# A change to a kernel

A Trainium2 kernel in raw Bass. Each change is traced through the code before it is run; then its result is given, and at the end why.

## The inputs

From the reference program:

~~~python
D_MODEL = 1024
BATCH = 1
SEQ = 256
DEPTH = 2
GRID_W = 64
MEM_LEN = 256
HEAD_DIM = 64
Q_BLOCK = 128
ROPE_THETA = 10000.0
LN_EPS = 1e-5
RMS_EPS = 1e-6
NA_HEADS = 4
NA_ROWS = 8
NA_COLS = 16
GQA_HEADS = 8
GQA_KV_HEADS = 2
GQA_GROUP = GQA_HEADS // GQA_KV_HEADS
MLA_HEADS = 4
MLA_Q_RANK = 256
MLA_KV_RANK = 128
MLA_NOPE = 64
MLA_ROPE = 32
MLA_V = 64
N_BRANCH = 3
A_WIDTH = NA_HEADS * HEAD_DIM
B_WIDTH = GQA_HEADS * HEAD_DIM
C_WIDTH = MLA_HEADS * MLA_V
IN_SPLITS = (A_WIDTH, A_WIDTH, A_WIDTH,
             B_WIDTH, GQA_KV_HEADS * HEAD_DIM, GQA_KV_HEADS * HEAD_DIM,
             MLA_Q_RANK, MLA_KV_RANK, MLA_ROPE,
             N_BRANCH * D_MODEL)
IN_COLS = sum(IN_SPLITS)
MEM_HEADS = 4
MEM_HEAD_DIM = D_MODEL // MEM_HEADS
D_FF = ((8 * D_MODEL // 3 + 127) // 128) * 128
N_EXPERTS = 8
TOP_K = 2
N_DENSE = (DEPTH + 1) // 2
N_MOE = DEPTH // 2
ALPHA = (2 * DEPTH) ** 0.25
BETA = (8 * DEPTH) ** -0.25
ATT_HEADS = D_MODEL // HEAD_DIM
MAX_REACH = 2048
def setup_inputs(seed=0):
    out = dict(first_inputs(seed))
    for name, value in second_inputs(seed + 1).items():
        if name != "x":
            out[name + "_2"] = value
    return out
def setup_inputs(seed=0):
    import zlib
    import numpy as np
    out = dict(_drawn_inputs(seed))
    spreads = {}
    factors = {'na_rpb': 2.83,
     'gqa_q_norm': 8.0,
     'gqa_k_norm': 8.0,
     'mla_q_norm': 4.377,
     'mla_kv_norm': 3.814,
     'ssm_a_re_2': 200.0,
     'ssm_glu_b_2': 8.0,
     'ssm_a_im_2': 30.76,
     'ssm_log_dt_2': 34.648,
     'ssm_b_re_2': 42.792,
     'ssm_b_im_2': 42.856,
     'ssm_c_re_2': 43.44,
     'ssm_c_im_2': 42.568}
    for name, (base, spread) in spreads.items():
        noise = np.random.default_rng([zlib.crc32(name.encode()), seed]).standard_normal(out[name].shape)
        drawn = base * np.exp(spread * noise) if base else spread * noise
        out[name] = jnp.asarray(drawn.astype(out[name].dtype))
    for name, factor in factors.items():
        out[name] = (out[name] * factor).astype(out[name].dtype)
    return out
~~~

## The kernel

This version passes the check below. Parts that the changes do not touch are left out, as marked.

~~~python
import itertools
from contextlib import ExitStack, contextmanager
import numpy as np
import concourse.bass as bass
from concourse import mybir
ALU = mybir.AluOpType
ACT = mybir.ActivationFunctionType
F32 = mybir.dt.float32
U32 = mybir.dt.uint32
AX = mybir.AxisListType
P = 128
T = 256
NT = T // P
D = 1024
KD = D // P
DEPTH = 2
GRID_W = 64
# ... lines 18 to 21 left out
NA_HEADS, NA_COLS = 4, 16
# ... lines 23 to 28 left out
N_EXPERTS = 8
# ... lines 30 to 33 left out
Z_WIDTHS = [512, 512, 416, 512] + [512] * 6
# ... lines 35 to 52 left out
SLOT = 4096
NSLOT, ALL_SLOTS = 6, 5
HID_CHUNKS = D_FF // 256
DOWN_GROUPS = [3, 3, 3, 3, 2, 2, 2, 2, 2]
QUAD = 32
N_GROUPS, GROUP, PASSES = 2, 4, 3
LIGHT, FEW = 2 * QUAD, 3 * QUAD
SLOTS, PUT_BLOCKS = 2 * P + 2 * QUAD, 4
PASS_SLOT = (0, 2 * P, P)
PASS_HID = (0, 512, 256)
HID_ROW = 640
KEY = 8
# ... lines 65 to 71 stand in the diff
PUT_CHUNK = HID_CHUNKS - 1
SUM_CHUNKS = (1, 3, 5, 7)
# ... lines 74 to 77 left out
C_TIME, C_IOTA8 = 736, 992
C_UPPER = 1000
C_END = 1128
def few_steps(g, passes):
    return LAST_DOWN if (g, passes) == (1, (2,)) else FEW_DOWN
def few_slot(first, i):
    return (first + FEW_FIRST + i) % NSLOT
# ... lines 85 to 96 left out
class Line:
    def __init__(self, eng, sems):
        self.eng, self.sems = eng, sems
        self.seen, self.reg, self.per = {}, None, {}
    def value(self, name, count):
# ... lines 102 to 104 left out
    def at(self, name, count):
        return self.sems(name), self.value(name, count)
    def next(self, name, k=1):
        self.seen[name] = self.seen.get(name, 0) + k
        return self.at(name, self.seen[name])
    def passed(self, name, k=1):
        self.seen[name] = self.seen.get(name, 0) + k
    @contextmanager
    def loop(self, n, per):
        before = dict(self.seen)
# ... lines 115 to 125 left out
    def __init__(self, name, n, views, filled="banks_filled", uses=0):
        self.name, self.n, self.views, self.filled = name, n, views, filled
        self.next, self.uses = 0, [uses] * n
# ... lines 129 to 131 left out
def program(nc, d, out, stop=None):
    ctx = ExitStack()
    with ctx:
        def sb(name, shape, dt=F32):
            return ctx.enter_context(nc.sbuf_tensor(name, shape, dt))
        sem_table = {}
        def sems(name):
            if name not in sem_table:
                sem_table[name] = ctx.enter_context(nc.semaphore(name))
            return sem_table[name]
        weights = sb("weights", [P, NSLOT, SLOT])
        h = sb("h", [P, NT, D])
        hT = sb("hT", [P, KD, T])
        big_flat = sb("big", [P, NT * EVEN_IN])
# ... lines 146 to 151 left out
        const = sb("const", [P, C_END])
# ... lines 153 to 158 left out
        smax = sb("smax", [P, 2, NT])
# ... lines 160 to 168 left out
        chosen = sb("chosen", [P, NT, N_EXPERTS])
        place = sb("place", [P, NT, N_EXPERTS + 1])
        most = sb("most", [P, 1])
        count_key = sb("count_key", [P, N_EXPERTS])
        ranked = sb("ranked", [P, N_EXPERTS])
        order_i = sb("order_i", [P, N_EXPERTS], U32)
        over_second = sb("over_second", [P, NT, N_EXPERTS])
        order_f = sb("order_f", [P, N_EXPERTS])
        rank_place = sb("rank_place", [P, NT, N_EXPERTS])
# ... lines 178 to 188 stand in the diff
        ssm_cols = sb("ssm_cols", [P, 2, 4])
        e_min = sb("e_min", [P, 2, 2, NT])
# ... lines 191 to 248 left out
        by_rank = head_gain[:, 128:192].rearrange("p (r e) -> p r e", e=N_EXPERTS)
# ... lines 250 to 297 left out
        do_sums = [quarters(v) for v in (hT_flat, big_flat[:, 2048:4096])]
        y_out = big_flat[:, 0:2048].rearrange("p (t n) -> p t n", t=NT)
# ... lines 300 to 305 stand in the diff
        bank_mem = [ctx.enter_context(nc.psum_tensor(f"bank{i}", [P, 512], F32)) for i in range(4)]
        pairs = Banks("pair", 2, pair_mem)
# ... lines 308 to 310 left out
        jobs, tiles_used = {}, [0]
# ... lines 312 to 316 left out
        first_moe_tile = first_ffn_tile + HID_CHUNKS + len(FEW_DOWN) + len(Z_WIDTHS) + 2 + 3 + 2 + 8
# ... lines 318 to 333 left out
        def _(pe):
            L = Line(pe, sems)
            filled = {"banks_filled": 0, "all_filled": 0}
            few_tiles, few_taken = [0], [0] * NSLOT
# ... lines 338 to 392 left out
            def next_tile():
# ... lines 394 to 396 left out
                pe.wait_ge(*L.at(f"slot{s}_landed", 16 * (n // NSLOT + 1)))
                return s
            def few_fill(loads=1):
# ... lines 400 to 403 left out
                pe.wait_ge(*L.at(f"few{s}_landed", 16 * few_taken[s]))
# ... lines 405 to 410 left out
            def all_tile():
# ... lines 412 to 414 left out
                pe.wait_ge(*L.at(f"all{s}_landed", 16 * (n // ALL_SLOTS + 1)))
# ... lines 416 to 437 left out
            def entry(name, tname, src, widths, ready, in_halves=False):
                ahead, tiles, rows = {}, {}, set()
# ... lines 440 to 652 left out
            def projected(l, branch, first, nk, ready):
                s = next_tile()
                pe.wait_ge(*emptied((("m", l), "value", ready - 1)))
                def column(k, i):
                    if (k, i) == (nk - 1, 0):
                        pe.wait_ge(*emptied((("m", l), "value", ready)))
# ... lines 659 to 803 left out
            def cross(l):
# ... lines 805 to 820 left out
                seven_products(("qT", l, 0), hT_half, mem_sums, mem_tile_sums[1], first=True,
                               second=lambda: pe.wait_ge(*emptied((("hT", "mem", l), KD - 2))))
# ... lines 823 to 903 left out
            def first_accumulators(name):
                first = begin(pairs, (name, "A"), late=True)
# ... lines 906 to 908 left out
            def other_accumulators(name):
                second = begin(pairs, (name, "B"), late=True)
# ... lines 911 to 916 left out
            def seven_rows(name, rows, sums, tokens_of, ready, each_row, last_sum=None):
                early, later = begin(pairs, (name, "A"), late=True), begin(pairs, (name, "B"), late=True)
# ... lines 919 to 948 left out
            def dense_down(name):
                pe.wait_ge(*emptied((name, "up", HID_CHUNKS - 2)))
                outs = first_accumulators((name, "down"))
                slots = []
# ... lines 953 to 976 left out
                for i in (1, 2, 6, 5, 3, 7, 4):
                    for j, r in rest:
# ... lines 979 to 983 left out
                        if i == 4 and r == FEW_DOWN[j] // 2 - 1 and j < len(FEW_DOWN) - 1:
                            ins.then_inc(sems(f"slot{slots[j]}_used"), 1)
# ... lines 986 to 1047 left out
            def quad_columns(q, j):
                at = PASS_SLOT[q] + QUAD * (j % 2 if q == 1 else j)
                return slice(at, at + QUAD)
# ... lines 1051 to 1068 stand in the diff
            def few_up_pass(g, c, q, o, pair):
                for k in range(KD):
                    if c == 0 and q == 0:
                        pe.wait_ge(*emptied(("few_T", g, k)))
                    for j in range(4):
                        tile = up_rows(pair[owner(q, j)], k)
# ... lines 1075 to 1080 left out
            def few_down_pass(q, k0, nk, outs, pair, first_half=None):
                for i in range(1 if q == 1 else 2):
                    for k in range(nk):
                        for j in range(4):
# ... lines 1085 to 1089 left out
                            cols = quad_columns(q, j)
# ... lines 1091 to 1096 left out
            def few_pass(q, steps, pair, name=None):
                (a, _), (b, _) = pair
                for last, j, ins in steps:
                    if last and a != b and (q, j) in ((1, 2), (2, 1)):
                        ins.then_inc(sems(f"few{a}_used"), 1)
# ... lines 1102 to 1105 left out
                if q and name:
                    slot_owed[0] = f"few{b}_used"
                elif q:
                    ins.then_inc(sems(f"few{b}_used"), 1)
            def few_up(g, c):
                early = g == 0 and c < EARLY
                if early:
                    pair, light = early_chunk(c)
                else:
                    pair = few_pair()
# ... lines 1116 to 1124 stand in the diff
                    name = ("few_up", g, c, q)
                    o = begin(banks, name, late=True)
                    few_pass(q, few_up_pass(g, c, q, o, pair), pair, name)
# ... lines 1128 to 1143 left out
            def few_down(g, passes):
# ... lines 1145 to 1149 left out
                for n, nk in enumerate(few_steps(g, passes)):
                    final = k0 + nk == KF
                    pe.wait_ge(*L.at("hidden_turned", HID_CHUNKS * g + (k0 + nk + 1) // 2))
                    for q in passes:
                        if q != 1:
                            pair = few_pair(shared=nk * D < SLOT)
# ... lines 1156 to 1196 left out
            def loop_experts(n, per, body):
# ... lines 1198 to 1203 left out
                for ring, b in ((all_pairs, before[1]), (all_banks, before[2])):
                    for i in range(ring.n):
                        step = ring.uses[i] - b[i]
# ... lines 1207 to 1214 left out
            def moe():
# ... lines 1216 to 1237 left out
                with pe.Else():
# ... lines 1239 to 1247 left out
                    for s in range(NSLOT):
                        pe.sem_inc(sems(f"few{s}_used"), few_uses(tiles_used[0], s))
# ... lines 1250 to 1443 left out
            def odd():
# ... lines 1445 to 1466 left out
                for c in range(2):
                    both, third = begin(pairs, ("do", c), late=True), begin(banks, ("do", c, "third"), late=True)
                    first, second, last = both[:, 0, :], both[:, 1, :], begin(banks, ("do", c, "last"), late=True)
# ... lines 1470 to 1475 left out
                    slots = []
# ... lines 1477 to 1503 left out
                    else:
                        for i in (1, 2, 6, 5, 3, 7, 4):
                            for half in range(2):
# ... lines 1507 to 1511 left out
                                if i == 4 and half == 0:
                                    ins.then_inc(sems(f"slot{slots[half]}_used"), 1)
# ... lines 1514 to 1526 left out
            def filled(name):
                return L.at(jobs[name][0].filled, jobs[name][2])
# ... lines 1529 to 1535 left out
        def bc(ap, axis, shape):
            return ap.unsqueeze(axis).to_broadcast(shape)
        @block.vector
        def _(ve):
# ... lines 1540 to 1542 left out
            def link(ins):
                ins.then_inc(sems("vector_step"), 1)
                ve.wait_ge(*L.next("vector_step"))
# ... lines 1546 to 1567 left out
            def norm_slot():
                s = norms[0] % 2
                norms[0] += 1
                ve.wait_ge(*L.next(f"norm_par{s}_landed", 16))
# ... lines 1572 to 1601 left out
            def layer_norm():
                for t in range(NT):
                    ve.wait_ge(*L.next(f"x{t}_landed", 16))
# ... lines 1605 to 1649 left out
            def mixer(l):
# ... lines 1651 to 1674 left out
                for t in range(NT):
                    ve.tensor_copy(k_doubled[:, t, :].rearrange("p (g c w) -> p g c w", g=GQA_KV, w=HD),
                                   bc(zb[:, t, GQA_HEADS:GQA_HEADS + GQA_KV, :], 2, [P, GQA_KV, 2, HD]))                      .then_inc(sems("k_doubled"), 1)
# ... lines 1678 to 1684 left out
                ve.tensor_copy(pe_doubled.rearrange("p t (c w) -> p t c w", w=ROPE_C),
                               bc(k_rope[:, :, :], 2, [P, NT, 4, ROPE_C])).then_inc(sems("pe_doubled"), 1)
# ... lines 1687 to 1720 left out
                def gate_weights(x):
                    n = wo_tile - 9 + x
                    ve.wait_ge(*L.at(f"slot{n % NSLOT}_landed", 16 * (n // NSLOT + 1)))
# ... lines 1724 to 1821 left out
                for i in range(PAIRS + 2):
                    if i < PAIRS:
# ... lines 1824 to 1826 left out
                        if i < PAIRS_A:
                            for hh in range(2):
                                ve.wait_ge(*L.next(f"bias{hh}_landed", 16))
# ... lines 1830 to 1872 left out
            def weight_sums(n, sums, i):
# ... lines 1874 to 1876 left out
                if i == 0:
                    ve.wait_ge(*L.at(f"slot{ls}_landed", 16 * ln))
                    ve.wait_ge(*L.at(f"slot{rs}_landed", 16 * rn))
# ... lines 1880 to 1887 left out
            def cross(l):
# ... lines 1889 to 1895 left out
                def ahead(i):
# ... lines 1897 to 1932 left out
                store((name, "value", 0), 0)
# ... lines 1934 to 1936 left out
                for m in range(1, MEM_HEADS):
                    store((name, "value", m), m)
# ... lines 1939 to 1945 stand in the diff
                o, free = bank(("router", 1))
                ve.tensor_copy(logit[:, :, :], o[:, 0, 0:NT * 8].rearrange("p (t n) -> p t n", t=NT)).then_inc(free, 1)
# ... lines 1948 to 1951 left out
                for t in range(NT):
                    ins = ve.tensor_scalar(over_second[:, t, :], logit[:, t, :], top[:, t, 1:2], None, ALU.is_ge)
# ... lines 1954 to 1959 left out
                iota8 = const[:, C_IOTA8:C_IOTA8 + 8]
                ve.wait_ge(*filled(("counts",)))
                o, free = bank(("counts",))
                ve.scalar_tensor_tensor(count_key[:, :], o[:, 0:8], float(KEY), iota8, ALU.mult, ALU.subtract).then_inc(free, 1)
# ... lines 1964 to 1979 stand in the diff
                ve.memset(gate[:, :, 8:9], 0.0)
                link(ve.tensor_scalar(most[:, :], ranked[:, 4:5], float(KEY * (FEW - LIGHT)), ranked[:, 0:1], ALU.add, ALU.max))
                ve.tensor_copy(most_i, most[:, :]).then_inc(sems("count_ready"), 1)
                ve.wait_ge(*L.next("chosen_ready"))
                ve.wait_ge(*filled(("places",)))
                o, free = bank(("places",))
                ve.tensor_tensor(place[:, :, 0:8], o[:, 0:16].rearrange("p (t n) -> p t n", t=NT), chosen[:, :, :],
                                 ALU.mult).then_inc(free, 1)
                link(ve.tensor_copy(order_f[:, :], order_i[:, :]))
                link(ve.tensor_tensor(by_rank[:, :, :], bc(order_f[:, :], 2, [P, 8, 8]), bc(iota8, 1, [P, 8, 8]), ALU.is_equal))
                ve.wait_ge(*emptied(("places",)))
                ranked_columns(place, rank_place)
                ve.wait_ge(*L.next("count_ready"))
            def ranked_columns(src, dst):
                for t in range(NT):
                    ins = ve.tensor_tensor(by_token[:, t, :, :], by_rank[:, :, :], bc(src[:, t, 0:8], 1, [P, 8, 8]), ALU.mult)
                link(ins)
                link(ve.tensor_reduce(dst[:, :, :], by_token[:, :, :, :], AX.X, ALU.add))
            def gates():
# ... lines 1999 to 2002 left out
                iota8 = const[:, C_IOTA8:C_IOTA8 + 8]
                for t in range(NT):
                    ve.tensor_scalar(tmp8[:, t, :], iota8, top_f[:, t, 0:1], rstd[:, t, 3:4], ALU.is_equal, ALU.mult)
                    ins = ve.tensor_scalar(gate[:, t, 0:8], iota8, top_f[:, t, 1:2], rstd[:, t, 4:5],
                                           ALU.is_equal, ALU.mult)
                link(ins)
                link(ve.tensor_tensor(gate[:, :, 0:8], gate[:, :, 0:8], tmp8[:, :, :], ALU.add))
# ... lines 2010 to 2016 stand in the diff
                                         bc(const[:, C_TIME + 1:C_TIME + 1 + LIGHT], 1, [P, 2, LIGHT]),
                                         bc(at[:, x, :], 2, [P, 2, LIGHT]), ALU.is_equal)
                    ve.tensor_tensor(third.rearrange("p (y n) -> p y n", y=2),
                                     bc(const[:, C_TIME + 1 + LIGHT:C_TIME + 1 + FEW], 1, [P, 2, QUAD]),
                                     bc(at[:, 0, :], 2, [P, 2, QUAD]), ALU.is_equal).then_inc(sems("picks_ready"), 1)
# ... lines 2022 to 2028 stand in the diff
                    third = pick[:, t, 2 * P:SLOTS].rearrange("p (y n) -> p y n", y=2)
                    for copy_of in range(2):
                        own = 2 * P + (P + LIGHT) * copy_of
                        other = 2 * P + LIGHT + LIGHT * copy_of
                        o = gated[g][:, t, own:own + LIGHT].rearrange("p (y n) -> p y n", y=2)
                        ve.memset(gated[g][:, t, other:other + LIGHT], 0.0)
                        ins = ve.tensor_tensor(o, third, bc(at[:, 0, :], 2, [P, 2, QUAD]), ALU.mult)
                ins.then_inc(sems("gated_ready"), 1)
                L.passed("gated_ready")
            def few_turned(c, q):
                for j in range(4):
                    rows = slice(QUAD * j, QUAD * j + QUAD)
                    for r in range(4):
                        if q == 1:
                            cols = slice(PASS_HID[q] + QUAD * r, PASS_HID[q] + QUAD * r + QUAD)
# ... lines 2044 to 2106 left out
            def moe(row):
# ... lines 2108 to 2110 left out
                route()
                picks(0)
                gates()
                for k in range(KD):
                    few_gathered(0, k)
                gated_picks(0)
                link(ve.tensor_scalar(h[:, :, :], h[:, :, :], ALPHA, None, ALU.mult))
                largest = ve.value_load(most_i[0:1, 0:1], min_val=0, max_val=2 * KEY * T)
                start = dict(L.seen)
                with ve.If(largest > KEY * FEW):
# ... lines 2121 to 2123 left out
                    with L.loop(N_EXPERTS, PER_EXPERT) as ex:
                        ffn_body(("ffn", 1), bass.ds(ex, 1))
# ... lines 2126 to 2171 left out
            def sums_of_tile(at, bufs, done="sums_ready"):
                s, landed = at
                ve.wait_ge(*L.at(f"slot{s}_landed", 16 * landed))
# ... lines 2175 to 2234 left out
            def sums_of_down(j):
                s, landed = ffn_tile(HID_CHUNKS + j)
                ve.wait_ge(*L.at(f"slot{s}_landed", 16 * landed))
# ... lines 2238 to 2275 left out
            def rows_added_in_turn(name, par, alpha, halves=False):
                k5, k1 = d_kept
                early, early_free = bank((name, "A"))
# ... lines 2279 to 2295 left out
                add(0, 1, early[:, 1, :]).then_inc(early_free, 1)
# ... lines 2297 to 2309 left out
            def rows_added(name, par, alpha=1.0):
# ... lines 2311 to 2319 left out
                first, second = bank((name, "A"))[0], bank((name, "B"))[0]
# ... lines 2321 to 2541 left out
            def odd():
# ... lines 2543 to 2546 left out
                def ahead(c):
# ... lines 2548 to 2666 left out
        def _(act):
# ... lines 2668 to 2748 left out
            def rows_kept_in_turn(name):
                for label, dest, o in ((1, d_kept[1], bank((name, "B"))[0][:, 0, :]),
                                       (5, d_kept[0], bank((name, "A"))[0][:, 1, :])):
                    act.wait_ge(*filled((name, label)))
                    act.activation(dest, o, ACT.Copy).then_inc(sems("rows_kept"), 1)
# ... lines 2754 to 2771 left out
            def mixer(l):
# ... lines 2773 to 2843 left out
                for i in range(PAIRS + 1):
                    gate_work_ahead(i)
                    if i < PAIRS:
# ... lines 2847 to 2851 left out
                        for hh in range(2):
                            for t in range(NT):
                                p = m_prob[i % 2][:, hh, t, :]
                                low, total = e_min[:, i % 2, hh, t:t + 1], e_sum[:, i % 2, hh, t:t + 1]
# ... lines 2856 to 2862 left out
                    if i:
                        act.wait_ge(*filled((name, "probT", i - 1)))
                        if i >= 2:
                            act.wait_ge(*filled((name, "value", i - 2)))
# ... lines 2867 to 2870 left out
            def ssm_params():
# ... lines 2872 to 2875 left out
                act.wait_ge(*L.next("ssm_re"))
                act.activation(rho, re, ACT.Exp)
# ... lines 2878 to 2896 stand in the diff
            act.wait_ge(*L.at("biases_set", 1))
            act.activation(rsum[:, 0, 0:1], bias_values[:, 0:1], ACT.Sqrt)
# ... lines 2899 to 2911 left out
            for l in range(DEPTH):
# ... lines 2913 to 2919 left out
                if on(f"mem{l}"):
# ... lines 2921 to 2929 left out
                    rows_kept_in_turn(("xo", l))
                    rows(("hT", "ffn", l))
                if on(f"ffn{l}"):
# ... lines 2933 to 2935 left out
                        ssm_params()
                        rows(("hT", "mix", 1))
# ... lines 2938 to 2944 stand in the diff
                            with L.loop(N_EXPERTS, PER_EXPERT):
                                ffn_body(("ffn", l))
# ... lines 2947 to 3074 left out
        def _(gp):
            L = Line(gp, sems)
            filled, bank, emptied = consumer(L)
# ... lines 3078 to 3091 stand in the diff
                elif n >= 2:
                    gp.wait_ge(*L.at("rows_embedded", 1))
                    gp.wait_ge(*L.at("normed", NT * (n - 1) + (n == 8)))
                gp.dma_start(norm_par[:, n % 2, :, :].rearrange("p a n -> p (a n)"),
                             d["norms"][n:n + 1, :].to_broadcast([P, 2 * D])).then_inc(sems(f"norm_par{n % 2}_landed"), 16)
            gp.wait_ge(*L.next("const_landed", 16))
            gp.dma_start(router_w[:, :, :], d["router"].rearrange("p (k n) -> p k n", n=N_EXPERTS))\
# ... lines 3099 to 3101 left out
            for l in range(DEPTH):
                if on(f"mix{l}"):
# ... lines 3104 to 3110 left out
                    for m in range(PAIRS_A):
                        if m or l:
                            gp.wait_ge(*emptied((("m", l - (m == 0)), "score", (m - 1) % PAIRS_A)))
                        for hh in range(2):
                            gp.dma_start(bias[:, hh, :, :], d["bias"][l, 2 * m + hh].rearrange("p (t k) -> p t k", t=NT))\
                              .then_inc(sems(f"bias{hh}_landed"), 16)
# ... lines 3117 to 3121 left out
                    if l == 0:
                        norm_params(3)
# ... lines 3124 to 3130 stand in the diff
                gp.wait_ge(*L.at("normed", NT * 6 + 1))
                gp.dma_start(att[:, 2048:4096], d["ssm_w"]).then_inc(sems("ssm_w_landed"), 16)
# ... lines 3133 to 3137 left out
                def stepped(ins):
                    ins.then_inc(sems("pool_step"), 1)
                    gp.wait_ge(*L.next("pool_step"))
# ... lines 3141 to 3156 left out
                for b in range(SSM_TILES // 2):
# ... lines 3158 to 3162 left out
                    gp.tensor_tensor(tb, S, scanned[:, 0, :, :], ALU.mult).then_inc(sems("pool_step"), 1)
                    gp.wait_ge(*L.next("pool_step"))
# ... lines 3165 to 3174 left out
        def _(sp):
            L = Line(sp, sems)
# ... lines 3177 to 3179 left out
            def load(src, width):
# ... lines 3181 to 3183 left out
                if s in lent:
                    sp.wait_ge(*L.at(f"few{s}_used", lent.pop(s)))
                into(s, i // NSLOT, src, width)
            def load_all(i, src, width):
                s = i % ALL_SLOTS
                sp.wait_ge(*L.at(f"all{s}_used", i // ALL_SLOTS + 1))
                sp.dma_start(weights[:, s, 0:width], src).then_inc(sems(f"all{s}_landed"), 16)
            def into(s, before, src, width):
                if before:
                    sp.wait_ge(*L.at(f"slot{s}_used", before))
                sp.dma_start(weights[:, s, 0:width], src).then_inc(sems(f"slot{s}_landed"), 16)
# ... lines 3195 to 3197 left out
            def expert(up, down, groups):
                for c in range(HID_CHUNKS):
                    yield up[:, c * 4096:(c + 1) * 4096], 4096
                k0 = 0
                for nk in groups:
                    yield down[:, k0 * 1024:(k0 + nk) * 1024], nk * 1024
# ... lines 3204 to 3216 stand in the diff
            def up_of(e, c):
                return d["moe_up"][bass.ds(e, 1)].rearrange("e p n -> p (e n)")[:, c * SLOT:(c + 1) * SLOT]
# ... lines 3219 to 3255 stand in the diff
                    for passes in DOWN_TURNS[g]:
                        steps = few_steps(g, passes)
                        parts += [("moe_down", D * sum(steps[:n]), D * nk, pair) for n, nk in enumerate(steps)
                                  for pair in range(2) if 2 * pair in passes]
                    for name, at, width, pair in parts:
                        for x in (2 * pair, 2 * pair + 1):
                            if name == "moe_up" and (at == 0 if g else at == EARLY * SLOT and x % 2 == 0):
                                mine[x] = few_ranked(mine[x])
                            src = d[name][bass.ds(mine[x], 1)].rearrange("e p n -> p (e n)")[:, at:at + width]
                            s = few_slot(first, fill)
                            into = SLOT // 2 if width < SLOT and x % 2 else 0
                            if into == 0:
                                sp.wait_ge(*L.at(f"few{s}_used", taken[s]))
                            sp.dma_start(weights[:, s, into:into + width], src).then_inc(sems(f"few{s}_landed"), 16)
# ... lines 3270 to 3276 stand in the diff
            token_row(0)
            sp.dma_start(const[:, C_ID:C_ID + P], d["const"][:, C_ID:C_ID + P]).then_inc(sems("ident_landed"), 16)
            sp.dma_start(weights[:, 0, 0:half], d["w_in"][0][:, 0:half]).then_inc(sems("half_tile_landed"), 16)
            sp.dma_start(first_columns[:, :, :], d["first_columns"].rearrange("p (c k) -> p c k", c=2))\
              .then_inc(sems("columns_landed"), 16)
            token_row(1)
            sp.dma_start(weights[:, 0, half:2 * half], d["w_in"][0][:, half:2 * half]).then_inc(sems("slot0_landed"), 16)
            n[0] += 1
            for l in range(DEPTH):
                if on(f"mix{l}"):
                    parts = weight_tiles(KD, Z_WIDTHS, KD)
                    for c, _, nk, w, off in parts[:4]:
                        if (l, c) != (0, 0):
                            load(d["w_in"][l][:, off:off + nk * w], nk * w)
                        if (l, c) == (0, 1):
                            sp.dma_start(const[:, P:C_END], d["const"][:, P:C_END]).then_inc(sems("const_landed"), 16)
# ... lines 3293 to 3306 left out
                if on(f"ffn{l}"):
# ... lines 3308 to 3310 left out
                    else:
                        first = n[0]
                        assert first == first_moe_tile
                        loaded_ahead()
                        sp.wait_ge(*L.next("order_ready"))
                        loads = few_loads(first)
                        ahead = [next(loads) for _ in range(FEW_AHEAD)]
# ... lines 3318 to 3326 stand in the diff
                                for i, (src, width) in enumerate(expert(up, down, DOWN_GROUPS)):
                                    load_all(i, src, width)
                        with sp.Else():
                            for _ in loads:
                                pass
                        lent.update((s, few_uses(first, s)) for s in range(NSLOT))
# ... lines 3333 to 3349 left out
            for t, a, z in parts:
                sp.wait_ge(*L.next("rows_done"))
                sp.dma_start(rows[:, t, a:z], h[:, t, a:z]).then_inc(sems("out_stored"), 16)
            sp.wait_ge(sems("out_stored"), 16 * len(parts))
# ... lines 3354 to 3356 left out
    out, at = np.empty((P, k // P * n), w.dtype), 0
# ... lines 3358 to 3366 left out
def _window_index():
    rows = T // GRID_W
    r, c = np.arange(T) // GRID_W, np.arange(T) % GRID_W
    first = np.clip(c - NA_COLS // 2, 0, GRID_W - NA_COLS)
# ... lines 3371 to 3386 left out
    for at, rot in ((C_COSB, HD), (C_COSC, ROPE_C)):
# ... lines 3388 to 3486 left out
~~~

## The check

Each version is built for the chip and then run in the instruction-level simulator with its race detector on. The run must end, and the outputs must be finite and agree with the reference within bounds. A version can fail by a data race, a semaphore race, a deadlock, NaN or inf, wrong values, a read of memory that it has not written, or a refusal by the build. The simulator fills memory that was never written with NaN and refuses most reads of bytes that still belong to an earlier tile. The race detector takes semaphore waits and drains, with what follows from them, as order. Queue order serves between TensorE's matmuls and transposes, except in the row-tile case below; on another engine it does not order a compute instruction's write after an earlier compute instruction's read, whatever the distance. It also counts as data races, when nothing orders them, two engines on one PSUM bank and 32-partition quadrant, reads included; two matmuls from different row tiles of one tiling mode into one bank and quadrant; and two Pool instructions in which different Q7 cores both read or both write the same 16 partitions, the cores being counted from each operand's start partition. A wait on an engine's compute instruction covers its earlier compute instructions. Most reads of SBUF or PSUM bytes last written under another tensor's name are refused, padding included.

## Change 1, to the kernel above

~~~diff
--- before.py
+++ after.py
@@ -65,7 +65,8 @@
 FEW_DOWN = [4, 4, 4, 4, 4, 2]
 LAST_DOWN = [4, 4, 4, 4, 2, 2, 2]
 EARLY, EARLY_FILLS, EARLY_AT = 2, 6, 2048
-FIRST_FILLS, LOADED_FILLS = ((0, 1), (4, 5)), (2, 3)
+PAIR_FILLS = ((0, 1), (2, 3), (4, 5))
+RANKS = (slice(0, 4, 3), slice(1, 3))
 FEW_FILLS = N_GROUPS * (GROUP * (HID_CHUNKS + len(FEW_DOWN) - 1) + 2) - EARLY
 FEW_FIRST = -FEW_FILLS % NSLOT
 FEW_AHEAD = GROUP
@@ -178,11 +179,12 @@
         rank_gate = sb("rank_gate", [P, NT, N_EXPERTS])
         bias_values = sb("bias_values", [P, 3])
         gate_tokens = sb("gate_tokens", [P, 1024])
-        moe_i = sb("moe_i", [P, 4], mybir.dt.int32)
-        most_i, where_i, other_i = moe_i[:, 0:1], moe_i[:, 1:3], moe_i[:, 3:4]
+        moe_i = sb("moe_i", [P, 8], mybir.dt.int32)
+        most_i, other_at, first_at, other_i = moe_i[:, 0:1], moe_i[:, 1:3], moe_i[:, 3:5], moe_i[:, 5:7]
         class_key, first_bonus = gate[:, 0, 0:N_EXPERTS], gate[:, 1, 0:N_EXPERTS]
         early_parts = [[bias[:, :, :, :].rearrange("p b t n -> p (b t n)"), gate_tokens[:, :],
                         norm_par[:, 0, :, :].rearrange("p a n -> p (a n)")], [big_flat[:, EARLY_AT:EARLY_AT + SLOT]]]
+        early_parts.append([big_flat[:, 0:2048], big_flat[:, 6144:8192]])
         early_rows = [[part[:, at:at + 512] for part in parts for at in range(0, part.shape[1], 512)] for parts in early_parts]
         ssm_par = sb("ssm_par", [P, 3, SSM_TILES])
         ssm_s = sb("ssm_s", [P, 16, SSM_TILES])
@@ -300,6 +302,9 @@
         ssm_v = [ssm_s[:, i, :] for i in range(16)]
         def e_queries(t):
             return (0, P) if t == 0 else (P, P + T)
+        def pair_slots(slots, cols):
+            low, step = min(slots), abs(slots[1] - slots[0])
+            return weights[:, low:low + step + 1:step, cols]
         def table(col, n):
             return const[:, col:col + NT * n].rearrange("p (t n) -> p t n", t=NT)
         pair_mem = [ctx.enter_context(nc.psum_tensor(f"pair{i}", [P, NT, 512], F32)) for i in range(2)]
@@ -1051,18 +1056,16 @@
             def owner(q, j):
                 return j % 2 if q == 1 else j // 2
             def early_chunk(c):
-                fills = [few_slot(tiles_used[0], n) for n in FIRST_FILLS[c]]
+                slots = [[few_slot(tiles_used[0], n) for n in fills] for fills in PAIR_FILLS]
+                if c == 0:
+                    pe.wait_ge(*L.next("early_copied", 2))
+                    pe.wait_ge(*L.at("other0_landed", 32))
+                    few_tiles[0] += EARLY_FILLS
+                    return [[(a, 0), (b, 0)] for a, b in zip(slots[0], slots[1])]
                 pe.wait_ge(*L.next("early_copied"))
-                pe.wait_ge(*L.at(f"other{c}_landed", 16))
-                if c == 0:
-                    second = [few_slot(tiles_used[0], n) for n in LOADED_FILLS]
-                    pe.wait_ge(*L.at(f"few{second[0]}_landed", 16))
-                    for s in second:
-                        few_taken[s] += 1
-                    few_tiles[0] += EARLY_FILLS
-                    return [[(a, 0), (b, 0)] for a, b in zip(fills, second)]
+                pe.wait_ge(*L.at("other1_landed", 16))
                 pe.wait_ge(*L.at("second0_landed", 16 * len(early_parts[0])))
-                return [[(a, 0), (None, early_rows[i])] for i, a in enumerate(fills)]
+                return [[(a, 0), (None, early_rows[i])] for i, a in enumerate(slots[2])]
             def up_rows(place, k):
                 s, at = place
                 return at[k] if s is None else weights[:, s, at + 512 * k:at + 512 * k + 512]
@@ -1116,9 +1119,7 @@
                 for q in range(PASSES):
                     if q == 2 and early:
                         pair = light
-                        if c == 0:
-                            pe.wait_ge(*L.at(f"few{light[1][0]}_landed", 16))
-                        else:
+                        if c:
                             pe.wait_ge(*L.at("second1_landed", 16))
                     elif q == 2:
                         pair = few_pair()
@@ -1939,7 +1940,7 @@
                 rows_added_in_turn(("xo", l), norm_slot(), ALPHA, True)
             def route():
                 ve.memset(ones, 1.0)
-                link(ve.tensor_scalar(first_bonus, const[:, C_IOTA8:C_IOTA8 + 8], 0.0, 0.5, ALU.is_equal, ALU.mult))
+                link(ve.tensor_scalar(first_bonus, const[:, C_IOTA8:C_IOTA8 + 8], 1.0, -0.5, ALU.is_equal, ALU.mult))
                 ve.scalar_tensor_tensor(first_bonus, const[:, C_IOTA8:C_IOTA8 + 8], -1.0 / 16, first_bonus,
                                         ALU.mult, ALU.add)
                 ve.wait_ge(*filled(("router", 1)))
@@ -1964,16 +1965,18 @@
                 ve.wait_ge(*emptied(("counts",)))
                 link(ve.max(ranked[:, :], count_key[:, :]))
                 link(ve.scalar_tensor_tensor(class_key, count_key[:, :], ranked[:, 3:4], first_bonus, ALU.is_ge, ALU.add))
-                link(ve.max(order_f[:, :], class_key))
+                ve.max(order_f[:, :], class_key).then_inc(sems("classes_sorted"), 1)
+                ve.wait_ge(*L.next("classes_sorted"))
                 ve.max_index(order_i[:, :], order_f[:, :], class_key).then_inc(sems("order_ready"), 1)
+                ve.wait_ge(*L.next("order_ready"))
+                ve.tensor_tensor(other_i, order_i[:, 0:4:3], order_i[:, 4:8:3], ALU.add).then_inc(sems("order_ready"), 1)
+                L.passed("order_ready")
                 for t in range(NT):
                     ve.tensor_scalar(tmp8[:, t, :], iota8, top_f[:, t, 0:1], None, ALU.is_equal)
                     ins = ve.tensor_scalar(chosen[:, t, :], iota8, top_f[:, t, 1:2], None, ALU.is_equal)
                 link(ins)
                 ve.tensor_tensor(chosen[:, :, :], chosen[:, :, :], tmp8[:, :, :], ALU.add)\
                   .then_inc(sems("chosen_ready"), 1)
-                ve.wait_ge(*L.next("order_ready"))
-                ve.tensor_tensor(other_i, order_i[:, 0:1], order_i[:, 4:5], ALU.add).then_inc(sems("other_ready"), 1)
                 ve.tensor_tensor(rstd[:, :, 0], top[:, :, 1], top[:, :, 0], ALU.subtract)\
                   .then_inc(sems("top_gap"), 1)
                 ve.memset(place[:, :, :], -1.0)
@@ -2010,7 +2013,7 @@
                 ranked_columns(gate, rank_gate)
             def picks(g):
                 for t in range(NT):
-                    at = rank_place[:, t, :].rearrange("p (x g y) -> p g x y", x=2, g=2)[:, g, :, :]
+                    at = rank_place[:, t, :].rearrange("p (x y) -> p x y", x=2)[:, :, RANKS[g]]
                     first, third = pick[:, t, 0:2 * P], pick[:, t, 2 * P:SLOTS]
                     for x in range(2):
                         ve.tensor_tensor(first[:, x * P:(x + 1) * P].rearrange("p (y n) -> p y n", y=2),
@@ -2022,7 +2025,7 @@
                 ve.wait_ge(*L.next("picks_ready", NT))
             def gated_picks(g):
                 for t in range(NT):
-                    at = rank_gate[:, t, :].rearrange("p (x g y) -> p g x y", x=2, g=2)[:, g, :, :]
+                    at = rank_gate[:, t, :].rearrange("p (x y) -> p x y", x=2)[:, :, RANKS[g]]
                     for x in range(2):
                         a, o = [v[:, t, x * P:(x + 1) * P].rearrange("p (y n) -> p y n", y=2) for v in (pick, gated[g])]
                         ve.tensor_tensor(o, a, bc(at[:, x, :], 2, [P, 2, LIGHT]), ALU.mult)
@@ -2878,19 +2881,20 @@
                 act.wait_ge(*L.next("ssm_phase"))
                 act.activation(sn, tau, ACT.Sin, scale=TURN)
                 act.activation(cs, x, ACT.Sin, scale=TURN).then_inc(sems("ssm_lam"), 1)
-            def first_expert_copied():
+            def early_tiles_copied():
                 act.wait_ge(*L.next("where_ready"))
-                role = act.value_load(where_i[0:1, 1:2], min_val=0, max_val=1)
-                for c in range(EARLY):
-                    act.wait_ge(*L.at(f"early{c}_landed", 16 * len(early_parts[c])))
-                    slots = [few_slot(first_moe_tile, n) for n in FIRST_FILLS[c]]
-                    assert slots[1] == slots[0] + 1
+                role = [act.value_load(first_at[0:1, e:e + 1], min_val=0, max_val=1) for e in range(2)]
+                act.wait_ge(*L.at("early0_landed", 16 * len(early_parts[0])))
+                for x, pair, e in ((0, 0, 0), (2, 1, 1), (1, 2, 0)):
+                    if x == 2:
+                        act.wait_ge(*L.at("early1_landed", 16 * (len(early_parts[1]) + len(early_parts[2]))))
+                    slots = [few_slot(first_moe_tile, n) for n in PAIR_FILLS[pair]]
                     for s in slots:
                         act.wait_ge(*L.at(f"slot{s}_used", sum(j % NSLOT == s for j in range(first_moe_tile))))
                     at = 0
-                    for part in early_parts[c]:
+                    for part in early_parts[x]:
                         n = part.shape[1]
-                        dest = weights[:, slots[0]:slots[0] + 2, at:at + n][:, bass.ds(role, 1), :]
+                        dest = pair_slots(slots, slice(at, at + n))[:, bass.ds(role[e], 1), :]
                         ins = act.activation(dest.rearrange("p s n -> p (s n)"), part, ACT.Copy)
                         at += n
                     ins.then_inc(sems("early_copied"), 1)
@@ -2938,7 +2942,7 @@
                     else:
                         act.wait_ge(*L.next("top_gap"))
                         act.activation(rstd[:, :, 1], rstd[:, :, 0], ACT.Exp).then_inc(sems("second_exp"), 1)
-                        first_expert_copied()
+                        early_tiles_copied()
                         act.wait_ge(*L.next("count_ready"))
                         largest = act.value_load(most_i[0:1, 0:1], min_val=0, max_val=2 * KEY * T)
                         with act.If(largest > KEY * FEW):
@@ -3078,14 +3082,12 @@
             gp.memset(bias_values[:, 0:1], ROUND)
             gp.memset(bias_values[:, 2:3], RMS_EPS)
             gp.memset(bias_values[:, 1:2], TURN / 4).then_inc(sems("biases_set"), 1)
-            def first_expert_role():
-                gp.wait_ge(*L.next("order_ready"))
-                gp.tensor_copy(smax[:, 0, 0:1], order_i[:, 0:1]).then_inc(sems("pool_step"), 1)
-                gp.wait_ge(*L.next("pool_step"))
-                gp.tensor_scalar(smax[:, 1, 0:1], smax[:, 0, 0:1], 0.0, None, ALU.is_equal)
-                gp.tensor_scalar(smax[:, 1, 1:2], smax[:, 0, 0:1], 0.0, None, ALU.is_gt).then_inc(sems("pool_step"), 1)
-                gp.wait_ge(*L.next("pool_step"))
-                gp.tensor_copy(where_i, smax[:, 1, :]).then_inc(sems("where_ready"), 1)
+            def first_experts_places():
+                gp.wait_ge(*L.next("classes_sorted"))
+                gp.tensor_scalar(other_at[:, 0:1], order_f[:, 0:1], 0.95, None, ALU.is_ge)
+                gp.tensor_scalar(other_at[:, 1:2], order_f[:, 3:4], 0.5, None, ALU.is_ge)
+                gp.tensor_scalar(first_at[:, 0:1], order_f[:, 0:1], 0.95, None, ALU.is_lt)
+                gp.tensor_scalar(first_at[:, 1:2], order_f[:, 3:4], 0.5, None, ALU.is_lt).then_inc(sems("where_ready"), 1)
             def norm_params(n):
                 if n >= 10:
                     gp.wait_ge(*L.at("row_summed", NT))
@@ -3124,7 +3126,7 @@
                 if on(f"ffn{l}"):
                     norm_params(7 if l else 4)
                     if l:
-                        first_expert_role()
+                        first_experts_places()
                         gp.wait_ge(*filled(("few_up", 0, EARLY - 1, PASSES - 1)))
                         norm_params(6)
             if on("even"):
@@ -3204,13 +3206,13 @@
                     k0 += nk
             def loaded_ahead():
                 sp.wait_ge(*L.at("normed", NT * 5))
-                for c in range(EARLY):
-                    if c == 1:
-                        sp.wait_ge(*filled((("xo", 1), 5)))
+                for x, (e, c) in enumerate(((0, 0), (0, 1), (1, 0))):
+                    if x:
+                        sp.wait_ge(*filled((("xo", 1), 5 if x == 1 else 6)))
                     at = c * SLOT
-                    for part in early_parts[c]:
+                    for part in early_parts[x]:
                         n = part.shape[1]
-                        sp.dma_start(part, d["moe_up"][0][:, at:at + n]).then_inc(sems(f"early{c}_landed"), 16)
+                        sp.dma_start(part, d["moe_up"][e][:, at:at + n]).then_inc(sems(f"early{min(x, 1)}_landed"), 16)
                         at += n
             def few_ranked(i):
                 return sp.value_load(order_i[0:1, i:i + 1], min_val=0, max_val=N_EXPERTS - 1)
@@ -3219,37 +3221,34 @@
             def slot_free(s, first):
                 sp.wait_ge(*L.at(f"slot{s}_used", sum(j % NSLOT == s for j in range(first))))
             def few_early(first, mine):
-                for i in range(2):
-                    s = few_slot(first, LOADED_FILLS[i])
-                    mine[2 * i + 1] = few_ranked(2 * i * 2 + 1)
-                    slot_free(s, first)
-                    sp.dma_start(weights[:, s, :], up_of(mine[2 * i + 1], 0)).then_inc(sems(f"few{s}_landed"), 16)
-                    yield f"few{s}_landed"
-                    if i == 0:
-                        sp.wait_ge(*L.next("other_ready"))
-                        other = sp.value_load(other_i[0:1, 0:1], min_val=0, max_val=N_EXPERTS - 1)
-                        sp.wait_ge(*L.next("where_ready"))
-                        role = sp.value_load(where_i[0:1, 0:1], min_val=0, max_val=1)
-                    slots = [few_slot(first, n) for n in FIRST_FILLS[i]]
+                sp.wait_ge(*L.next("order_ready"))
+                sp.wait_ge(*L.next("where_ready"))
+                other, role = [None] * 2, [None] * 2
+                for x, (pair, e, c) in enumerate(((0, 0, 0), (1, 1, 0), (2, 0, 1))):
+                    if x < 2:
+                        other[e] = sp.value_load(other_i[0:1, e:e + 1], min_val=e, max_val=e + N_EXPERTS - 1) - e
+                        role[e] = sp.value_load(other_at[0:1, e:e + 1], min_val=0, max_val=1)
+                    slots = [few_slot(first, n) for n in PAIR_FILLS[pair]]
                     for s in slots:
                         slot_free(s, first)
-                    dest = weights[:, slots[0]:slots[0] + 2, :][:, bass.ds(role, 1), :].rearrange("p s n -> p (s n)")
-                    sp.dma_start(dest, up_of(other, i)).then_inc(sems(f"other{i}_landed"), 16)
-                    yield f"other{i}_landed"
+                    dest = pair_slots(slots, slice(0, SLOT))[:, bass.ds(role[e], 1), :].rearrange("p s n -> p (s n)")
+                    sp.dma_start(dest, up_of(other[e], c)).then_inc(sems(f"other{c}_landed"), 16)
+                    yield f"other{c}_landed", 16 if c else 32
                 for i in range(2):
-                    sp.wait_ge(*L.next("early_copied"))
+                    mine[2 * i + 1] = few_ranked(mine[2 * i + 1])
+                    sp.wait_ge(*L.next("early_copied", 2 * i + 1 - i))
                     at = SLOT
                     for part in early_parts[i]:
                         n = part.shape[1]
                         src = d["moe_up"][bass.ds(mine[2 * i + 1], 1)].rearrange("e p n -> p (e n)")[:, at:at + n]
                         sp.dma_start(part, src).then_inc(sems(f"second{i}_landed"), 16)
                         at += n
-                    yield f"second{i}_landed"
+                    yield f"second{i}_landed", 16 * len(early_parts[i])
             def few_loads(first):
                 taken = [int(any(few_slot(first, n) == s for n in range(EARLY_FILLS))) for s in range(NSLOT)]
                 fill = EARLY_FILLS
                 for g in range(N_GROUPS):
-                    mine = [2 * g, 2 * g + 1, 4 + 2 * g, 5 + 2 * g]
+                    mine = [x + y for x in (0, 4) for y in range(4)[RANKS[g]]]
                     if g == 0:
                         yield from few_early(first, mine)
                     parts = [("moe_up", 4096 * c, 4096, pair) for c in range(0 if g else EARLY, HID_CHUNKS) for pair in range(2)]
@@ -3270,7 +3269,7 @@
                             if width == SLOT or into:
                                 taken[s] += 1
                                 fill += 1
-                            yield f"few{s}_landed"
+                            yield f"few{s}_landed", 16 * taken[s]
             def token_row(t):
                 sp.dma_start(h[:, t, :], d["x"][t * P:(t + 1) * P, :]).then_inc(sems(f"x{t}_landed"), 16)
             half = KD // 2 * Z_WIDTHS[0]
@@ -3318,9 +3317,9 @@
                         sp.wait_ge(*L.next("count_ready"))
                         largest = sp.value_load(most_i[0:1, 0:1], min_val=0, max_val=2 * KEY * T)
                         with sp.If(largest > KEY * FEW):
-                            for name in ahead:
-                                sp.wait_ge(*L.at(name, 16))
-                            sp.wait_ge(*L.at("early_copied", EARLY))
+                            for name, value in ahead:
+                                sp.wait_ge(*L.at(name, value))
+                            sp.wait_ge(*L.at("early_copied", 3))
                             with L.loop(N_EXPERTS, PER_EXPERT) as ex:
                                 up = d["moe_up"][bass.ds(ex, 1)].rearrange("e p n -> p (e n)")
                                 down = d["moe_down"][bass.ds(ex, 1)].rearrange("e p n -> p (e n)")
~~~

### Trace

1. The diff, hunk by hunk.
- Constants: `PAIR_FILLS` replaces `FIRST_FILLS`/`LOADED_FILLS`; `RANKS` selects ranks (0,3) and (1,2).
- Buffers: `moe_i` grows from 4 to 8 int32 and is re-divided; a third `early_parts` entry takes `big_flat` 0:2048 and 6144:8192.
- `pair_slots`: a strided view of two weight slots.
- PE `early_chunk`, `few_up`: new counts on `early_copied` and `other0_landed`; the early `few` waits go.
- `route`: new `first_bonus`, `classes_sorted`, a second increment of `order_ready`, a two-wide `other_i`; `other_ready` goes.
- `picks`, `gated_picks`: columns by `RANKS`.
- ACT `early_tiles_copied`: three copies, two roles.
- Pool `first_experts_places`: reads `order_f` in place of `order_i`, with no scratch.
- SP: a third early load, a new `few_early`, yields of (name, value), and new waits in the If.

2. Class keys. `first_bonus` is -0.5 at expert 1, plus -e/16. Expert 0 gets 0, expert 1 gets -0.5625, expert 7 gets -0.4375. With +1 for the heavy four, expert 0 sorts to rank 0 (1.0) or rank 4 (0.0), and expert 1 to rank 3 (0.4375) or rank 7. `other_i` adds ranks 0+4 and 3+7, giving the other expert plus 0 or plus 1; SP subtracts `e`. This is consistent.

3. Roles. If expert 0 is heavy, `order_f[0]` is 1.0, so `other_at[0]` is 1 and `first_at[0]` is 0, the heavy slot. If expert 1 is heavy, `order_f[3]` is 0.4375, so `first_at[1]` is 1. Is that inverted? The view of `pair_slots` starts at the lower slot. `HID_CHUNKS` is 2816/256 = 11, `FEW_FILLS` is 2·(4·16+2)-2 = 130, and `FEW_FIRST` is 2. `first_moe_tile` is `first_ffn_tile` + 42. The first FFN tile is not printed. If layer 0 also takes 10+2+3+2+8 = 25 tiles, the base is 27 mod 6 = 3, and the pairs are slots (3,4), (5,0), (1,2). The old assert on fills (0,1) and (4,5) agrees with that. In (5,0) the view begins at slot 0, the light fill, so index 1 is the heavy slot 5. The reversed comparison then fits.

4. `early_copied`. ACT increments it to 1 (part 0), 2 (part 2) and 3 (part 1). PE waits 2, then 3. SP waits `2*i+1-i`, so 1 for i=0 and 2 more, 3, for i=1, before it overwrites parts 0 and 1. Each overwrite follows its copy. `early1_landed` reaches 16·(1+2) = 48, all of which ACT awaits before either big part is read.

5. Landing counts. `other0_landed` carries two DMAs and every waiter asks for the full 32; `other1_landed` is 16. No early DMA now touches `few{s}_landed`, and PE's `few_taken` no longer counts one, so the first later fill waits for 16. SP's later yields would name 32 there, but only the first four yields are waited on: other0 at 32 twice, other1 at 16, second0 at 48. These counts close.

6. `order_ready`. `max_index` makes it 1, VectorE waits 1, then `other_i` makes it 2. SP waits `L.next` once outside and once in `few_early`: 1, then 2. VectorE's own wait separates the increments. The Pool no longer consumes it, and no wait can be met by a mistaken increment.

7. Pool operands. `other_at` and `first_at` are columns 1:3 and 3:5 of `moe_i`, all SBUF, with disjoint bytes. The four instructions only read `order_f` and each writes its own column. `where_ready` on the last covers the earlier ones. Their reads come after `classes_sorted` at 1, incremented by `ve.max(order_f...)`, so read-after-write is ordered.

8. Who writes `order_f` afterwards? In `route`, VectorE later runs `link(ve.tensor_copy(order_f[:, :], order_i[:, :]))`. It covers all 8 columns, among them 0:1 and 3:4, which the Pool reads. Does anything order those Pool reads before this write? The VectorE waits between `ve.max` and this copy are these:
- `classes_sorted` and the first `order_ready`: both incremented by VectorE.
- the `link` waits: VectorE's own `vector_step`.
- `chosen_ready`: incremented by VectorE.
- `filled(("places",))`: incremented by PE, whose result rests on `chosen`.

The Pool signals the end of its reads only through `where_ready`. Its printed consumers are ACT's `early_tiles_copied` and SP's `few_early`. ACT passes on `early_copied`, which PE awaits in `early_chunk`, a consumer of the gathered tokens that exist only after `route` and `picks(0)`. So PE cannot carry that order back into the `places` product. ACT's `second_exp` precedes its wait on `where_ready`.

9. Could an earlier Pool event cover it? The Pool reaches `first_experts_places` after `norm_params(7)`, and its first instruction there waits for the same `classes_sorted`. Any Pool signal raised before then says nothing of these reads. The next Pool work is a wait on `few_up`, far later. The body of `route` from `ve.max` to the copy is printed without a gap, so no VectorE wait hides there. The Trainium skill's architecture overview states that engines run in parallel and synchronise only through semaphores. The read of `order_f` by the Pool and its overwrite by VectorE therefore have no ordering chain. Before the change the Pool read `order_i`, which VectorE does not rewrite in the printed lines.

10. Remaining places. The second PE group uses ranks 1,2,5,6, and SP's `mine` gives [1,2,5,6]; group 0 gives [0,3,4,7]. `picks` slices the same ranks per half. The new `big_flat` ranges rest on the wait for label 6 of `("xo", 1)` and on aliases whose lines are left out, so they stay open.

11. Weighing. The counts, ranks and roles hold on the printed lines; the `big_flat` ranges are only possible risks. The write to `order_f` after an unacknowledged Pool read is missing its order on every schedule, even if the Pool usually reads first. A detector that goes by semaphores should report a write-after-read race in `route`, before any output is compared.

Verdict before the run: it fails with a data race (chance of passing: 10 in 100).

### Result

The version failed with a data race.

~~~text
RaceCondition: Single-core race (core 0)
WRITE(order_f) without proper synchronization with prior op READ(order_f) which is Pool instruction #32, but this WRITE is only synchronized with Pool instructions through #7.
Prior Instruction I-14221 :  PL TensorScalarPtr out=[dt.int32@moe_i_set+3:[[8, 128], [1, 1]]] in=[dt.float32@order_f_set:[[8, 128], [1, 1]], 0.95] op0=AluOpType.is_lt reverse0=False op1=AluOpType.bypass reverse1=False apply_transpose=False is_tensor_scalar_addr=False is_scalar_tensor_tensor=False is_tensor_tensor_scan=False negate_second_output=False 
Current Instruction I-10484 : DVE TensorCopy out=[dt.float32@order_f_set:[[8, 128], [1, 8]]] in=[dt.uint32@order_i_set:[[8, 128], [1, 8]]]  update:S[vector_step]++1
~~~

## Trying a fix

Step 8 found this fault. The message's `is_lt` 0.95 read of `order_f` is Pool instruction #32; VectorE's WRITE, the copy from `order_i`, is synchronized only through Pool #7. VectorE must wait for `where_ready`, incremented by the last Pool read, before that copy.

~~~diff
--- before.py
+++ after.py
@@ -1989,4 +1989,5 @@
                 ve.tensor_tensor(place[:, :, 0:8], o[:, 0:16].rearrange("p (t n) -> p t n", t=NT), chosen[:, :, :],
                                  ALU.mult).then_inc(free, 1)
+                ve.wait_ge(*L.next("where_ready"))
                 link(ve.tensor_copy(order_f[:, :], order_i[:, :]))
                 link(ve.tensor_tensor(by_rank[:, :, :], bc(order_f[:, :], 2, [P, 8, 8]), bc(iota8, 1, [P, 8, 8]), ALU.is_equal))
~~~

A wait for `where_ready` at 1 covers all four Pool reads before the copy. The Pool needs `classes_sorted`, which VectorE increments earlier, so no cycle shows in the printed lines; the waits inside `norm_params(7)` likely hold by then. No other engine's count changes. The main risk is a second fault hidden so far: the new `big_flat` ranges 0:2048 and 6144:8192 rest on left-out lines about label 6 of `("xo", 1)`. Passing remains more likely than not. Chance of passing: 69 in 100.

The patched version failed with a data race.

~~~text
RaceCondition: Single-core race (core 0)
WRITE(big) without proper synchronization with prior op READ(big) which is Activation instruction #340, but this WRITE is only synchronized with Activation instructions through #335.
Prior Instruction I-13663 : ACT Activation out=[dt.float32@weights_set:R[Activation_tmp_13661][[24576, 128], [1, 2048]]] in=[dt.float32@big_set+6144:[[10240, 128], [1, 2048]], 0, 1, 0] func=ActivationFunctionType.Copy  update:S[early_copied]++1
Current Instruction I-10538 : DVE TensorTensor out=[dt.float32@big_set+7040:[[10240, 128], [1, 128]]] in=[dt.float32@att_set+5120:[[6144, 128], [1, 128]], dt.float32@rank_gate_set:[[16, 128], [3, 2], [0, 64]]] op=AluOpType.mult 
~~~

### A second try, on top of the first

The first fault is gone; one it hid now shows. Activation #340 copies `big` from 6144, 2048 wide, the last part of x=2 in `early_tiles_copied`, and makes `early_copied` 2. VectorE's WRITE at `big`+7040 uses `rank_gate` with step 3, hence `RANKS[0]` and `gated_picks(0)`. With t=0 and x=0 its 128 columns, 7040:7168, lie inside 6144:8192; `gated[0]` likely spans 640 columns from there. The change's added `early_parts` entry caused the overlap. VectorE is ordered only through Activation #335, likely by `second_exp`. A repair must order `gated_picks(0)` after count 2. PE's wait in `early_chunk` comes too late to carry this. Waiting directly before `gated_picks(0)` keeps the new buffers, where moving either would depend on left-out layouts.

~~~diff
--- before.py
+++ after.py
@@ -2118,4 +2118,5 @@
                 for k in range(KD):
                     few_gathered(0, k)
+                ve.wait_ge(*L.next("early_copied", 2))
                 gated_picks(0)
                 link(ve.tensor_scalar(h[:, :, :], h[:, :, :], ALPHA, None, ALU.mult))
~~~

Count 2 covers the copies of parts 0 and 2, so every write of `gated_picks(0)` inside 6144:8192 follows its read. Those copies need `where_ready`, landed loads and used slots, none of which rests on `gated_picks(0)`, so no deadlock is expected. The third increment follows the two counted ones on the same engine, hence is no semaphore race. The remaining risk is another left-out alias of `big_flat` 0:2048, or a fault in the later loads. A pass is likelier than not. Chance of passing: 76 in 100.

The patched version passed the check.

The run confirms that the two added waits, together, pass the check; the patched version was not run on a chip. The patch cures both faults with real order and undoes no line of the change. It gives up two overlaps: VectorE's copy with the Pool's reads, and `gated_picks(0)` with ACT's first two copies. The 640-column span that the second try gives `gated[0]` is too small: for each `t` the printed lines of `gated_picks` write columns 0:512 of its row, so the two rows take at least 1024 columns. The patch does not depend on the span, since its wait stands before the first of these writes. Two other guesses, each marked likely, rest on left-out lines: that the waits inside `norm_params(7)` hold by then, and `second_exp` as the link through #335.

## Why change 1 failed

Two rules decide the case. Both are the check's, and the Trainium skill's architecture overview supports them: engines run in parallel and are ordered only through semaphores.

A buffer that another engine still reads may be reused as scratch only after a wait that follows the read. Before the change the Pool read `order_i`, which no printed VectorE line rewrites, so the reuse of `order_f` touched no data of the Pool.

A staging area that holds data for a later copy may be overwritten only after that copy. Before the change the `big_flat` part of the staging ended at column 6144, below the columns that `gated_picks(0)` writes, so that write needed no order after ACT's copy of that part.

A chip could be harmed by either. A late Pool would compare expert indices with 0.95 or 0.5 and send early tiles to the wrong slots; a late ACT would copy gated picks in place of some of the weights. No run shows either timing on a chip (not run).

The trace in hindsight. Step 8 decided the first failure by listing VectorE's waits between `ve.max` and the copy; step 9 ruled out an earlier Pool signal. Both hold, and the first message names that pair.

Recounted: 11 chunks, 130 fills, `FEW_FIRST` 2, 48 for `early1_landed`, 1 then 3 for SP's `early_copied`. Step 3's slot numbers rest on a guessed first FFN tile.

Step 10 left the `big_flat` ranges open and step 11 called them only possible risks. The second run showed one to be a real fault. The layout of `gated[0]` is left out, so the printed lines alone could not settle it. What they did show is that step 4 checked `early_copied` only against SP's reloads of parts 0 and 1, and nothing in the trace checked who next writes the memory of part 2. The patched version orders `gated_picks(0)` after that copy.

To carry over. When a change moves another engine's read to a different buffer, or stages data in a new range, look for later reuse of that memory as scratch, and check that the writer waits on something that follows the new read.
